# A change to a kernel

A Trainium2 kernel in Tile. Each change is traced through the code before it is run; then its result is given, and at the end why.

## The inputs

From the reference program:

~~~python
D_MODEL = 1024
BATCH = 1
SEQ = 512
DEPTH = 1
N_GROUPS_A = 8
GROUP_DIM_A = 64
WIDTH_A = N_GROUPS_A * GROUP_DIM_A
CHUNK = 128
N_HEADS_B = 8
HEAD_DIM_B = 64
WIDTH_B = N_HEADS_B * HEAD_DIM_B
MOBA_BLOCK = 256
MOBA_TOPK = 3
Q_BLOCK = 64
ROPE_THETA = 10000.0
D_FF = 2816
CONV_WIDTH = 3
DEEPNORM_ALPHA = (2.0 * DEPTH) ** 0.25
DEEPNORM_BETA = (8.0 * DEPTH) ** -0.25
LN_EPS = 1e-5
PROJ_WIDTH = 2 * WIDTH_A + 3 * WIDTH_B + 2 * D_MODEL
kernel_name = "hybrid_sgu_moba_convffn_deepnorm"
_first_inputs = setup_inputs
_narrow_inputs = setup_inputs
~~~

The reference program's inputs, by name, type and shape:

~~~text
x: float32 [1, 512, 1024]
w_in: float32 [1, 1024, 4608]
b_gate: float32 [1, 2048]
sgu_ln_g: float32 [1, 512]
sgu_ln_b: float32 [1, 512]
w_spatial: float32 [1, 8, 128, 128]
b_spatial: float32 [1, 8, 128]
w_branch_a: float32 [1, 512, 1024]
w_branch_b: float32 [1, 512, 1024]
w_out: float32 [1, 1024, 1024]
ln1_g: float32 [1, 1024]
ln1_b: float32 [1, 1024]
w_up: float32 [1, 1024, 5632]
conv_w: float32 [1, 3, 5632]
conv_b: float32 [1, 5632]
w_down: float32 [1, 2816, 1024]
ln2_g: float32 [1, 1024]
ln2_b: float32 [1, 1024]
~~~

## The kernel

This version passes the check below.

~~~python
from collections import deque
from contextlib import ExitStack
from functools import partial
import numpy as np
import concourse.bass as bass
import concourse.tile as tile
from concourse import mybir
from concourse._compat import with_exitstack
from concourse.masks import make_identity
F32 = mybir.dt.float32
F32R = mybir.dt.float32r
AF = mybir.ActivationFunctionType
ALU = mybir.AluOpType
AX = mybir.AxisListType
P = 128
S = 512
TT = S // P
D = 1024
KT = D // P
W = 512
NG = 8
NH = 8
HD = 64
HP = NH // 2
FF = 2816
NP = FF // P
ALPHA = float(2.0 ** 0.25)
EPS = 1e-5
THETA = 10000.0
CH = 1024
RAW_BUFS = 4
SPLIT_BUFS = 3
WAKE = 8
N_TOK = 5
C_GATE = 4 * N_TOK
C_BRANCH = C_GATE + 16
C_OUT = C_BRANCH + 8
C_UP = C_OUT + 8
C_DOWN = C_UP + 2 * NP
NQ = NP // 2
GROUPS = [(p, min(2, NQ - p)) for p in range(0, NQ, 2)]
TAIL = 3
NZ = 8
FIRST = [(w, g) for g in range(len(GROUPS))
         for w in (("B11", "Tq", "T3", "T2") if g < len(GROUPS) - 1 else ("T2", "B11", "T3", "Tq"))]
EARLY = {12: ("B21", 0), 16: ("B21", 1)}
LAST = [("B22", g) for g in range(TAIL, len(GROUPS))]
DOWN = []
for _n, _key in enumerate(FIRST):
    DOWN += [EARLY[_n], _key] if _n in EARLY else [_key]
DOWN += [("B21", g) for g in range(2, len(GROUPS))] + [("B22", g) for g in range(len(GROUPS))]
AT = {key: C_DOWN + i for i, key in enumerate(DOWN)}
N_CHUNKS = C_DOWN + len(DOWN)
PLAIN = {"B11": 0, "B12": 1, "B22": 2, "B21": 3}
SUMS = {"Tq": 0, "T3": 1, "T2": 2}
@with_exitstack
def decoder_layer(ctx: ExitStack, tc: tile.TileContext, wts, wd, xT, x, rope, wsp, par, sgu_gb, ln_gb, out):
    nc = tc.nc
    ctx.enter_context(tc.manual_schedule())
    const = ctx.enter_context(tc.tile_pool(name="const", bufs=1))
    big = ctx.enter_context(tc.tile_pool(name="big", bufs=18))
    ring = ctx.enter_context(tc.tile_pool(name="ring", bufs=SPLIT_BUFS))
    raws = ctx.enter_context(tc.tile_pool(name="raws", bufs=RAW_BUFS))
    t4 = ctx.enter_context(tc.tile_pool(name="t4", bufs=4))
    small = ctx.enter_context(tc.tile_pool(name="small", bufs=4))
    dram = ctx.enter_context(tc.tile_pool(name="dram", bufs=1, space=bass.MemoryType.DRAM))
    psum = ctx.enter_context(tc.tile_pool(name="psum", bufs=1, space=bass.MemoryType.PSUM))
    def unit(shape, dt, name):
        return big.tile(shape, dt, tag="u", name=name)
    def bank(i, name):
        return psum.tile([P, 512], F32, tag=f"bank{i}", name=name)
    def f32(ap):
        return ap.bitcast(F32)
    def split(hi, lo, src, sub=nc.vector):
        nc.scalar.activation(hi, src, AF.Copy)
        sub.tensor_sub(lo, src, f32(hi))
    fill = deque()
    def tick(n=1):
        for _ in range(min(n, len(fill))):
            fill.popleft()()
    def flush():
        tick(len(fill))
    prm = const.tile([P, 208], F32, name="prm")
    bg = prm[:, 0:16]
    bs = prm[:, 16:24]
    cw = prm[:, 24:24 + 132].rearrange("p (k f) -> p k f", k=3)
    cb = prm[:, 156:200]
    tabs = unit([P, 2, 4, 4, 64], F32, "tabs")
    sgb = tabs[:, 1].rearrange("p a b c -> p (a b c)")
    wt = unit([P, 2, NG, P], F32, "wt")
    raw, whl = {}, {}
    state = {"dma": 0, "split": 0}
    resident = set(range(C_OUT + 4, C_OUT + 8)) | {C_UP + 3} | {AT[key] for key in list(EARLY.values()) + LAST}
    with_chunk = {
        5: lambda: nc.sync.dma_start(tabs[:, 0], rope),
        8: lambda: nc.sync.dma_start(sgb, sgu_gb.partition_broadcast(P)),
        9: lambda: nc.sync.dma_start(wt[:, 0], wsp),
        10: lambda: nc.sync.dma_start(prm, par),
    }
    sums = dram.tile([3, P, NQ * 512], F32, name="sums")
    sum4 = dram.tile([2, P, NQ * 512], F32, name="sum4")
    fvs = dram.tile([NQ - NZ, P, 2, 3, 256], F32, name="fvs")
    x1s = dram.tile([2, P, 2 * D], F32, name="x1s")
    def source(i):
        if i < C_DOWN:
            return wts[i]
        w, g = DOWN[i - C_DOWN]
        p, n = GROUPS[g]
        at = wd[PLAIN[w]] if w in PLAIN else sums[SUMS[w]]
        return at[:, p * 512:(p + n) * 512]
    def issue(n):
        while state["dma"] < min(n, N_CHUNKS):
            i = state["dma"]
            raw[i] = raws.tile([P, CH], F32, tag="raw", name=f"raw{i}")
            if i == 0:
                for kk in range(2):
                    c = slice(kk * 512, (kk + 1) * 512)
                    nc.sync.dma_start(raw[i][:, c], wts[i][:, c])
            else:
                s = source(i)
                nc.sync.dma_start(raw[i][:, :s.shape[1]], s)
            if i in with_chunk:
                with_chunk[i]()
            state["dma"] += 1
    def split_to(n, sub=nc.vector):
        while state["split"] < min(n, N_CHUNKS):
            i = state["split"]
            issue(i + 1)
            if i in resident:
                t = unit([P, 2, CH], F32R, f"res{i}")
                h, l = t[:, 0], t[:, 1]
            else:
                h = ring.tile([P, CH], F32R, tag="wh", name=f"wh{i}")
                l = ring.tile([P, CH], F32R, tag="wl", name=f"wl{i}")
            n_c = source(i).shape[1]
            split(h[:, :n_c], l[:, :n_c], raw.pop(i)[:, :n_c], sub)
            whl[i] = (h, l)
            state["split"] += 1
            issue(i + 1 + RAW_BUFS)
    def chunk(i, ahead=3):
        split_to(i + ahead)
        return whl.pop(i)
    def mm3(ps, wh, wl, ah, al, w_moving, start, stop):
        if w_moving:
            nc.tensor.matmul(ps, ah, wh, start=start, stop=False)
            nc.tensor.matmul(ps, ah, wl, start=False, stop=False)
            nc.tensor.matmul(ps, al, wh, start=False, stop=stop)
        else:
            nc.tensor.matmul(ps, wh, ah, start=start, stop=False)
            nc.tensor.matmul(ps, wh, al, start=False, stop=False)
            nc.tensor.matmul(ps, wl, ah, start=False, stop=stop)
    def hl_tiles(name, n):
        ts = [unit([P, 2, 2, 512], F32R, f"{name}{i}") for i in range(n)]
        hi = lambda k: ts[k // 2][:, k % 2, 0]
        lo = lambda k: ts[k // 2][:, k % 2, 1]
        return ts, hi, lo
    ident = const.tile([P, P], F32, name="ident")
    make_identity(nc, ident)
    wake = bank(7, "wake")
    for i in range(WAKE):
        nc.tensor.matmul(wake[:, 0:P], ident, ident, start=True, stop=True)
    xs, xh, xl = hl_tiles("xT", KT // 2)
    xraw = [t4.tile([P, 2, 512], F32, tag="t4", name=f"xr{i}") for i in range(KT // 2)]
    nc.scalar.dma_start(xraw[0][:, 0], xT[:, 0])
    issue(1)
    nc.scalar.dma_start(xraw[0][:, 1], xT[:, 1])
    for i in range(1, KT // 2):
        nc.sync.dma_start(xraw[i], xT[:, 2 * i:2 * i + 2])
        issue(min(i + 1, RAW_BUFS))
    issue(RAW_BUFS)
    mask = const.tile([P, P], F32, name="mask")
    nc.gpsimd.memset(mask, 0.0)
    nc.gpsimd.affine_select(mask, mask, pattern=[[-1, P]], compare_op=ALU.is_ge, fill=-3.0e38,
                            base=0, channel_multiplier=1)
    mhalf = const.tile([P, TT], F32, name="mhalf")
    nc.gpsimd.memset(mhalf, -0.5)
    def first_splits():
        h = ring.tile([P, CH], F32R, tag="wh", name="wh0")
        l = ring.tile([P, CH], F32R, tag="wl", name="wl0")
        r = raw.pop(0)
        for kk in range(2):
            c = slice(kk * 512, (kk + 1) * 512)
            nc.scalar.activation(xh(kk), xraw[0][:, kk], AF.Copy)
            nc.vector.tensor_copy(h[:, c], r[:, c])
            nc.vector.tensor_sub(l[:, c], r[:, c], f32(h[:, c]))
            nc.vector.tensor_sub(xl(kk), xraw[0][:, kk], f32(xh(kk)))
        whl[0] = (h, l)
        state["split"] = 1
        issue(1 + RAW_BUFS)
    def proj_block(b, banks, hooks, done=None):
        for j in range(4):
            if b == 0:
                if j == 0:
                    first_splits()
                if j + 1 < 4:
                    split(xs[j + 1][:, :, 0], xs[j + 1][:, :, 1], xraw[j + 1])
            h, l = chunk(4 * b + j, 2 if b == 0 and j < 2 else 3)
            if j in hooks:
                hooks[j]()
            tok = lambda t: slice(t * P, (t + 1) * P)
            wc = lambda kk: slice(kk * 512, (kk + 1) * 512)
            if b == 0 and j == 0:
                for a, w in ((xh, h), (xh, l), (xl, h)):
                    for t in range(TT):
                        nc.tensor.matmul(banks[t], a(0)[:, tok(t)], w[:, wc(0)], start=(a is xh and w is h), stop=False)
            for i in range(2 * TT):
                kk, t = (i // TT, i % TT) if j < 3 else (i % 2, i // 2)
                k = 2 * j + kk
                if b == 0 and k == 0:
                    continue
                mm3(banks[t], h[:, wc(kk)], l[:, wc(kk)], xh(k)[:, tok(t)], xl(k)[:, tok(t)], True,
                    k == 0, k == KT - 1)
                tick()
                if k == KT - 1 and done:
                    done(t)
        flush()
    def whole(banks):
        return [((ps, 0, 512),) for ps in banks]
    def banks_of(name, ids):
        return [bank(i, f"{name}{t}") for t, i in enumerate(ids)]
    def rope_tile(ps, t, which, r, m):
        cosT, sinT = tabs[:, 0, 2 * which, t], tabs[:, 0, 2 * which + 1, t]
        pv, rv, mv = (z.rearrange("p (h d) -> p h d", h=NH) for z in (ps, r[:, t], m[:, t]))
        nc.vector.tensor_mul(mv[:, :, 0:32], pv[:, :, 32:64], sinT[:, None, 0:32].to_broadcast([P, NH, 32]))
        nc.vector.tensor_mul(mv[:, :, 32:64], pv[:, :, 0:32], sinT[:, None, 32:64].to_broadcast([P, NH, 32]))
        nc.vector.tensor_mul(rv, pv, cosT[:, None, :].to_broadcast([P, NH, HD]))
        nc.gpsimd.tensor_add(r[:, t], r[:, t], m[:, t])
    halves = ((slice(0, 64), slice(64, 128)), (slice(64, 128), slice(0, 64)))
    qs, kd, kl = [], [], []
    def put_q(z, tok):
        for (own, other), d in zip(halves, qs):
            nc.scalar.activation(d[own, :, tok], z[own], AF.Copy)
            nc.vector.tensor_sub(d[other, :, tok], z[own], f32(d[own, :, tok]))
    def put_k(z, tok):
        for (own, other), d, e in zip(halves, kd, kl):
            nc.scalar.activation(d[own, :, tok], z[own], AF.Copy)
            nc.vector.tensor_sub(e[own, :, tok], z[own], f32(d[own, :, tok]))
            nc.scalar.activation(d[other, :, tok], f32(d[own, :, tok]), AF.Copy)
            nc.vector.tensor_copy(e[other, :, tok], f32(e[own, :, tok]))
    def head_transpose(r, t, b, name, put):
        rv = r[:, t].rearrange("p (a k) -> p a k", a=HP)
        got = {}
        def one(hp):
            if hp == 0:
                got["ps"] = bank(b, name).rearrange("p (a k) -> p a k", a=HP)
            nc.tensor.transpose(got["ps"][:, hp], rv[:, hp], ident)
            if hp == HP - 1:
                nc.scalar.activation(rv, got["ps"], AF.Copy)
                put(rv, slice(t * P, (t + 1) * P))
        return [partial(one, hp) for hp in range(HP)]
    def rope_hooks(src, which, name, put, ids):
        r = unit([P, TT, 512], F32, f"{name}r")
        def ropes():
            m = unit([P, TT, 512], F32, f"{name}m")
            for t in range(TT):
                rope_tile(src[t], t, which, r, m)
        def transposes(ts):
            for t in ts:
                fill.extend(head_transpose(r, t, ids[t], f"{name}t{t}", put))
        return {0: ropes, 1: lambda: transposes((0, 1)), 2: lambda: transposes((2, 3))}
    units = [(hp, t) for hp in range(HP) for t in range(TT)]
    live, Y = {}, {}
    def qk(n, b0):
        hp, t = units[n]
        N = (t + 1) * P
        sc = [bank(b0 + s, f"s{n}_{s}") for s in range(2)]
        nm = small.tile([P, 2], F32, tag="nm", name=f"nm{n}")
        sm = small.tile([P, 2], F32, tag="sm", name=f"sm{n}")
        pr = t4.tile([P, 2, 512], F32, tag="t4", name=f"p{n}")
        def one():
            for s in range(2):
                q = qs[s][:, hp, t * P:(t + 1) * P]
                nc.tensor.matmul(sc[s][:, :N], q, kd[s][:, hp, :N], start=True, stop=False)
                nc.tensor.matmul(sc[s][:, :N], q, kl[s][:, hp, :N], start=False, stop=True)
            for s in range(2):
                nc.vector.tensor_add(sc[s][:, N - P:N], sc[s][:, N - P:N], mask)
                nc.vector.tensor_reduce(nm[:, s:s + 1], sc[s][:, :N], axis=AX.X, op=ALU.max, negate=True)
                nc.scalar.activation(pr[:, s, :N], sc[s][:, :N], AF.Exp, bias=nm[:, s:s + 1], accum_out=sm[:, s:s + 1])
            rc = small.tile([P, 2], F32, tag="rc", name=f"rc{n}")
            nc.vector.reciprocal(rc, sm)
            for s in range(2):
                nc.vector.tensor_scalar(pr[:, s, :N], pr[:, s, :N], rc[:, s:s + 1], None, op0=ALU.mult)
            live[n] = pr
        return [one]
    def pt(n, b0):
        hp, t = units[n]
        N = (t + 1) * P
        def one():
            ps, pr = [bank(b0 + s, f"tp{n}_{s}") for s in range(2)], live[n]
            tr = t4.tile([P, 2, 512], F32, tag="t4", name=f"pt{n}")
            for s in range(2):
                for k in range(t + 1):
                    c = slice(k * P, (k + 1) * P)
                    nc.tensor.transpose(ps[s][:, c], pr[:, s, c], ident)
                nc.scalar.activation(tr[:, s, :N], ps[s][:, :N], AF.Copy)
            live[n] = tr
        return [one]
    def av(n):
        hp, t = units[n]
        def one():
            if t == 0:
                Y[hp] = bank(2 + hp % 2, f"Y{hp}")
            tr = live.pop(n)
            for k in range(t + 1):
                for s in range(2):
                    nc.tensor.matmul(Y[hp][s * 64:s * 64 + 64, t * P:(t + 1) * P],
                                     v[:, k, (2 * hp + s) * 64:(2 * hp + s) * 64 + 64], tr[:, s, k * P:(k + 1) * P],
                                     start=(k == 0), stop=(k == t))
            if t == TT - 1:
                split(ybh(hp), ybl(hp), Y.pop(hp))
        return [one]
    kb = banks_of("k", (0, 1, 2, 3))
    proj_block(0, kb, {})
    kl.extend(unit([P, HP, S], F32R, f"kl{s}") for s in range(2))
    kd.extend(unit([P, HP, S], F32R, f"kd{s}") for s in range(2))
    qb = banks_of("q", (4, 5, 6, 7))
    proj_block(1, qb, rope_hooks(kb, 1, "k", put_k, (0, 1, 2, 3)))
    nc.gpsimd.affine_select(wt[:, 1], wt[:, 0], pattern=[[0, NG], [1, P]], compare_op=ALU.is_ge, fill=0.0,
                            base=0, channel_multiplier=-1)
    qs.extend(unit([P, HP, S], F32R, f"qs{s}") for s in range(2))
    va = banks_of("va", (0, 1, 2, 3))
    proj_block(2, va, rope_hooks(qb, 0, "q", put_q, (4, 5, 6, 7)))
    vg = unit([P, TT, W], F32, "vg")
    def v_norm():
        mv = small.tile([P, TT, 2], F32, tag="mv", name="mvA")
        rs = small.tile([P, TT], F32, tag="rs", name="rsA")
        for t in range(TT):
            nc.scalar.activation(vg[:, t], va[t], AF.Gelu)
            st = small.tile([P, 6], F32, tag="st", name=f"stA{t}")
            nc.vector.bn_stats(st, vg[:, t])
            nc.vector.bn_aggr(mv[:, t], st)
        nc.vector.tensor_scalar(rs, mv[:, :, 1], EPS, None, op0=ALU.add)
        nc.gpsimd.tensor_tensor(rs, rs, mhalf, op=ALU.pow)
        for t in range(TT):
            nc.vector.scalar_tensor_tensor(vg[:, t], vg[:, t], mv[:, t, 0:1], sgb[:, 0:W],
                                           op0=ALU.subtract, op1=ALU.mult)
            nc.vector.scalar_tensor_tensor(vg[:, t], vg[:, t], rs[:, t:t + 1], sgb[:, W:2 * W],
                                           op0=ALU.mult, op1=ALU.add)
    ua = banks_of("ua", (4, 5, 6, 7))
    proj_block(3, ua, {0: v_norm, 2: lambda: fill.extend(qk(0, 0)),
                       3: lambda: fill.extend([lambda: None] * 2 + pt(0, 2) + qk(1, 0))})
    u = unit([P, TT, W], F32, "u")
    ya, yah, yal = hl_tiles("yA", 2)
    def u_gelu():
        for t in range(TT):
            nc.scalar.activation(u[:, t], ua[t], AF.Gelu)
    def mix(i):
        ps = bank(4 + i, f"sg{i}")
        for a in range(2):
            g = 2 * i + a
            o = ps[:, a * 256:(a + 1) * 256].rearrange("p (c d) -> p c d", c=TT)
            nc.tensor.matmul(o, wt[:, 1, g], vg[:, :, g * 64:(g + 1) * 64], start=True, stop=True)
        for a in range(2):
            g = 2 * i + a
            o = ps[:, a * 256:(a + 1) * 256].rearrange("p (c d) -> p c d", c=TT)
            uu = u[:, :, g * 64:(g + 1) * 64]
            nc.vector.scalar_tensor_tensor(uu, o, bs[:, g:g + 1], uu, op0=ALU.add, op1=ALU.mult)
    yt = {}
    def ya_transpose(k, half):
        if half == 0:
            yt[k] = bank((4, 5, 6, 7)[k], f"yt{k}")
        for t in (2 * half, 2 * half + 1):
            nc.tensor.transpose(yt[k][:, t * P:(t + 1) * P], u[:, t, k * P:(k + 1) * P], ident)
        if half == 1:
            split(yah(k), yal(k), yt.pop(k))
    vb = banks_of("vb", (2, 3, 0, 1))
    v = unit([P, TT, W], F32, "v")
    def v_copy(t):
        if t < 2:
            nc.vector.tensor_copy(v[:, t], vb[t])
        else:
            nc.scalar.activation(v[:, t], vb[t], AF.Copy)
    proj_block(4, vb, {0: u_gelu, 1: lambda: fill.extend(partial(mix, i) for i in range(4)),
                       2: lambda: fill.extend(partial(ya_transpose, i // 2, i % 2) for i in range(8))}, v_copy)
    gt, yb = [], {}
    def yb_at(k, i):
        if k // 2 not in yb:
            yb[k // 2] = unit([P, 2, 2, 512], F32R, f"yB{k // 2}")
        return yb[k // 2][:, k % 2, i]
    ybh, ybl = (lambda k: yb_at(k, 0)), (lambda k: yb_at(k, 1))
    for n in range(16):
        h, l = chunk(C_GATE + n)
        ps = bank(n % 2, f"g{n}")
        slots = [[] for _ in range(KT)]
        if n < 13:
            slots[0] += qk(n + 2, 4)
        if n == 12:
            slots[6] += qk(15, 4)
        if n + 1 < 16:
            slots[3] += pt(n + 1, 6)
        slots[3] += av(n)
        for k in range(KT):
            mm3(ps, h[:, k * P:(k + 1) * P], l[:, k * P:(k + 1) * P], xh(k), xl(k), False, k == 0, k == KT - 1)
            for f in slots[k]:
                f()
        if n % 4 == 0:
            gt.append(unit([P, 4, 512], F32, f"gt{n // 4}"))
        nc.scalar.activation(gt[n // 4][:, n % 4], ps, AF.Identity, bias=bg[:, n:n + 1])
    xres = unit([P, 2, D], F32, "x01"), unit([P, 2, D], F32, "x23")
    def xt(t):
        return xres[t // 2][:, t % 2]
    lnp = unit([P, 2, D], F32, "lnp")
    mt, mh, ml = hl_tiles("m", KT // 2)
    for f in range(KT):
        h, l = chunk(C_BRANCH + f)
        ga, gb = gt[f // 4][:, f % 4], gt[2 + f // 4][:, f % 4]
        nc.scalar.activation(ga, ga, AF.Sigmoid)
        nc.scalar.activation(gb, gb, AF.Sigmoid)
        pa, pb = bank(4 + 2 * (f % 2), f"ba{f}"), bank(5 + 2 * (f % 2), f"bb{f}")
        for k in range(4):
            mm3(pa, h[:, k * P:(k + 1) * P], l[:, k * P:(k + 1) * P], yah(k), yal(k), False, k == 0, k == 3)
        for k in range(4):
            c = slice((4 + k) * P, (5 + k) * P)
            mm3(pb, h[:, c], l[:, c], ybh(k), ybl(k), False, k == 0, k == 3)
        nc.vector.tensor_mul(ga, pa, ga)
        nc.vector.tensor_mul(gb, pb, gb)
        nc.vector.tensor_add(ga, ga, gb)
        split(mh(f), ml(f), ga)
        if f == 2:
            for i in range(2):
                nc.gpsimd.dma_start(xres[i], x[:, 2 * i:2 * i + 2])
            nc.gpsimd.dma_start(lnp.rearrange("p a d -> p (a d)"), ln_gb[0].partition_broadcast(P))
    def tok_half(first, n_k, banks, ah, al, stop=True):
        for j in range(n_k // 2):
            h, l = chunk(first + j)
            for i in range(2 * TT):
                kk, t = (i // TT, i % TT) if 2 * j + 2 < n_k else (i % 2, i // 2)
                k = 2 * j + kk
                tok = slice(t * P, (t + 1) * P)
                for ps, lo, hi in banks[t]:
                    c = slice(kk * 512 + lo, kk * 512 + hi)
                    mm3(ps, h[:, c], l[:, c], ah(k)[:, tok], al(k)[:, tok], True, k == 0, stop and k == n_k - 1)
                tick()
    def residual(t, ps, lo, hi):
        nc.vector.scalar_tensor_tensor(xt(t)[:, lo:hi], xt(t)[:, lo:hi], ALPHA, ps, op0=ALU.mult, op1=ALU.add)
    def stats(t, st, i, lo, hi):
        nc.vector.bn_stats(st[:, i], xt(t)[:, lo:hi])
    def norm(t, st, i, quick):
        mv = small.tile([P, 2], F32, tag="mvl", name=f"mv{i}{t}")
        rs = small.tile([P, 1], F32, tag="rsl", name=f"rs{i}{t}")
        nc.vector.bn_aggr(mv, st.rearrange("p a b -> p (a b)"))
        nc.vector.tensor_scalar(rs, mv[:, 1:2], EPS, None, op0=ALU.add)
        nc.gpsimd.tensor_tensor(rs, rs, mhalf[:, 0:1], op=ALU.pow)
        halves = slice(0, 512), slice(512, 1024)
        for c in halves:
            nc.vector.scalar_tensor_tensor(xt(t)[:, c], xt(t)[:, c], mv[:, 0:1], lnp[:, 0, c],
                                           op0=ALU.subtract, op1=ALU.mult)
        for c in halves:
            if quick:
                nc.vector.scalar_tensor_tensor(xt(t)[:, c], xt(t)[:, c], rs, lnp[:, 1, c], op0=ALU.mult, op1=ALU.add)
            else:
                nc.scalar.activation(xt(t)[:, c], xt(t)[:, c], AF.Copy, scale=rs)
                nc.gpsimd.tensor_add(xt(t)[:, c], xt(t)[:, c], lnp[:, 1, c])
    b0 = banks_of("o0", (0, 1, 2, 3))
    tok_half(C_OUT, KT, whole(b0), mh, ml)
    split_to(C_OUT + 8)
    split_to(C_UP + 3, nc.gpsimd)
    sts = [small.tile([P, 2, 6], F32, tag="sts", name=f"st1{t}") for t in range(TT)]
    for t in range(TT):
        residual(t, b0[t], 0, 512)
        stats(t, sts[t], 0, 0, 512)
    res = [whl.pop(C_OUT + 4 + j) for j in range(4)]
    x1, x1h, x1l = hl_tiles("x1T", KT // 2)
    def x1_transpose(t):
        tok = slice(t * P, (t + 1) * P)
        got = {}
        def one(k):
            if k % 4 == 0:
                got["ps"] = bank(2 * (t % 2) + k // 4, f"xt{t}_{k // 4}").rearrange("p (b k) -> p b k", b=4)
            nc.tensor.transpose(got["ps"][:, k % 4], xt(t)[:, k * P:(k + 1) * P], ident)
            if k % 4 == 3:
                for i in (k // 2 - 1, k // 2):
                    b = 2 * (i % 2)
                    split(x1[i][:, :, 0, tok], x1[i][:, :, 1, tok], got["ps"][:, b:b + 2])
        fill.extend(partial(one, k) for k in range(KT))
    for t in range(TT):
        tok = slice(t * P, (t + 1) * P)
        ps = bank(4 + t, f"o1{t}")
        if t >= 2:
            x1_transpose(t - 2)
        for k in range(KT):
            h, l = res[k // 2]
            c = slice((k % 2) * 512, (k % 2) * 512 + 512)
            mm3(ps, h[:, c], l[:, c], mh(k)[:, tok], ml(k)[:, tok], True, k == 0, k == KT - 1)
            tick(2)
        flush()
        residual(t, ps, 512, 1024)
        stats(t, sts[t], 1, 512, 1024)
        norm(t, sts[t], 0, t >= 2)
    fu, fz, held = {}, [], {}
    def conv_ffn_tail(n, ps):
        p, odd = n // 2, n % 2
        ac = t4.tile([P, 2, 512], F32, tag="t4", name=f"cv{n}")
        fs = [s * NP + p + odd * NQ for s in range(2)]
        for s, f in enumerate(fs):
            nc.scalar.activation(ac[:, s], ps[s], AF.Identity, bias=cb[:, f:f + 1], scale=cw[:, 2, f:f + 1])
        for s, f in enumerate(fs):
            for tap, sh in ((1, 1), (0, 2)):
                nc.vector.scalar_tensor_tensor(ac[:, s, sh:], ps[s][:, :S - sh], cw[:, tap, f:f + 1], ac[:, s, sh:],
                                               op0=ALU.mult, op1=ALU.add)
        nc.scalar.activation(ac[:, 0], ac[:, 0], AF.Gelu)
        if not odd:
            held[p] = t4.tile([P, 4, 256], F32, tag="t4", name=f"sa{p}")
            nc.vector.tensor_mul(held[p][:, 2:4].rearrange("p a b -> p (a b)"), ac[:, 0], ac[:, 1])
            return
        if p < NZ:
            if p % 4 == 0:
                fz.append(unit([P, 4, 2, 256], F32, f"fz{p // 4}"))
            z = fz[p // 4][:, p % 4]
        else:
            z = ac[:, 1].rearrange("p (a b) -> p a b", a=2)
        sa = held.pop(p)
        def combine():
            nc.vector.tensor_mul(z.rearrange("p a b -> p (a b)"), ac[:, 0], ac[:, 1])
            nc.vector.tensor_sub(sa[:, 0], z[:, 0], sa[:, 2])
            nc.vector.tensor_add(sa[:, 1], sa[:, 3], sa[:, 0])
            nc.vector.tensor_sub(sa[:, 2], sa[:, 3], sa[:, 2])
            fu[p] = unit([P, 2, 4, 256], F32R, f"fu{p}")
            split(fu[p][:, 0], fu[p][:, 1], sa)
            if p >= NZ:
                return second
            return lambda: None
        def second():
            if p >= NZ:
                s4 = ac[:, 0, 0:256]
                nc.vector.tensor_sub(s4, sa[:, 1], z[:, 1])
                v2 = unit([P, 2, 3, 256], F32R, f"fvp{p}")
                split(v2[:, 0, 0:2], v2[:, 1, 0:2], z)
                split(v2[:, 0, 2], v2[:, 1, 2], s4)
                nc.sync.dma_start(fvs[p - NZ], f32(v2))
        if p == NQ - 1:
            return combine
        combine()()
    def up_banks(n):
        b = (4, 6, 0, 2)[n % 4]
        return [bank(b + s, f"up{n}_{s}") for s in range(2)]
    def up_part(ps, h, l, lo, hi):
        for k in range(KT):
            c = slice(k * P, (k + 1) * P)
            mm3(ps[:, lo:hi], h[:, c], l[:, c], x1h(k)[:, lo:hi], x1l(k)[:, lo:hi], False, k == 0, k == KT - 1)
            tick()
    stage = {}
    stage_at = {n: p for p, n in enumerate([2, 4] + list(range(3, 20, 2)))}
    stage_at = dict(zip(sorted(stage_at), range(NQ)))
    cols = lambda p: slice(p * 512, (p + 1) * 512)
    def stage_load(p):
        stage[p] = unit([P, 4, 512], F32, f"st{p}")
        nc.sync.dma_start(stage[p], wd[:, :, cols(p)].rearrange("a p c -> p a c"))
    def stage_add(p):
        s = stage[p]
        nc.vector.tensor_add(s[:, 0], s[:, 0], s[:, 1])
        nc.vector.tensor_add(s[:, 1], s[:, 1], s[:, 2])
        nc.vector.tensor_add(s[:, 2], s[:, 0], s[:, 2])
        nc.vector.tensor_add(s[:, 3], s[:, 2], s[:, 3])
    def stage_split(p):
        th = t4.tile([P, 2, 512], F32R, tag="t4", name=f"th{p}")
        split(th[:, 0], th[:, 1], stage[p][:, 3])
        stage[p] = stage[p], th
    def stage_store(p):
        s, th = stage.pop(p)
        nc.sync.dma_start(sums[:, :, cols(p)].rearrange("a p c -> p a c"), s[:, 0:3])
        nc.sync.dma_start(sum4[:, :, cols(p)].rearrange("a p c -> p a c"), f32(th))
    split_to(C_UP + 4, nc.gpsimd)
    first = [whl.pop(C_UP + i) for i in range(4)]
    up01 = [up_banks(0), up_banks(1)]
    for part in range(2):
        for j in range(2):
            for s in range(2):
                if part == 0 and s == 1 - j:
                    x1_transpose(2 + j)
                up_part(up01[j][s], *first[2 * j + s], part * 256, part * 256 + 256)
            flush()
            if part == 1 and j == 0:
                split_to(C_UP + 6)
                stage_load(0)
                conv_ffn_tail(0, up01[0])
    prev = up01[1]
    for n in range(2, NP):
        ps = up_banks(n)
        for s in range(2):
            up_part(ps[s], *chunk(C_UP + 2 * n + s), 0, S)
            if s == 0:
                if n - 2 in stage_at:
                    stage_store(stage_at[n - 2])
                if n == 3:
                    for i in range(2):
                        nc.sync.dma_start(x1s[i], xres[i].rearrange("p a d -> p (a d)"))
                if n + 1 in stage_at:
                    stage_load(stage_at[n + 1])
                conv_ffn_tail(n - 1, prev)
                if n - 1 in stage_at:
                    stage_split(stage_at[n - 1])
                if n in stage_at:
                    stage_add(stage_at[n])
        prev = ps
    split_to(C_DOWN + 3)
    combine_last = conv_ffn_tail(NP - 1, prev)
    acc = {"B11": banks_of("c1", (0, 1)), "Tq": banks_of("c5", (2, 3)), "T3": banks_of("c7", (4, 5)),
           "T2": banks_of("c6", (6, 7))}
    left = {"Tq": 0, "T2": 1, "T3": 2, "B11": 3}
    fvz, fvs4 = {}, {}
    def second_places(p):
        if p % 2 == 0:
            fvz[p // 2] = unit([P, 2, 2, 2, 256], F32R, f"fvz{p // 2}")
        if p % 4 == 0:
            fvs4[p // 4] = unit([P, 4, 2, 256], F32R, f"fvs{p // 4}")
        return fvz[p // 2][:, p % 2], fvs4[p // 4][:, p % 4]
    def second_operands(p):
        vz, vs = second_places(p)
        z = fz[p // 4][:, p % 4]
        s4 = t4.tile([P, 256], F32, tag="t4", name=f"s4_{p}")
        nc.vector.tensor_sub(s4, f32(fu[p][:, 0, 1]), z[:, 1])
        nc.vector.tensor_add(s4, f32(fu[p][:, 1, 1]), s4)
        split(vz[:, 0], vz[:, 1], z)
        split(vs[:, 0], vs[:, 1], s4)
    def load_fv(p):
        vz, vs = second_places(p)
        nc.gpsimd.dma_start(f32(vz), fvs[p - NZ, :, :, 0:2])
        nc.gpsimd.dma_start(f32(vs), fvs[p - NZ, :, :, 2])
    def second_half(w, p, hl, i):
        tok = slice(i * P, (i + 1) * P)
        if w == "B22":
            return fvs4[p // 4][:, p % 4, hl, tok]
        return fvz[p // 2][:, p % 2, hl, 1 if w == "B21" else 0, tok]
    def prod(ps, hl, kk, a, start, stop, lo=0, hi=512):
        c = slice(kk * 512 + lo, kk * 512 + hi)
        mm3(ps, hl[0][:, c], hl[1][:, c], a[0], a[1], True, start, stop)
    ring_order = [key for key in DOWN if AT[key] not in resident]
    def take(key):
        split_to(AT[key] + 1)
        n = ring_order.index(key)
        if n + 1 < len(ring_order):
            split_to(AT[ring_order[min(n + 2, len(ring_order) - 1)]] + 1)
        return whl.pop(AT[key])
    t4w = {}
    def load_t4(g):
        p0, np_ = GROUPS[g]
        if g < TAIL:
            t = unit([P, 2, CH], F32R, f"t4w{g}")
            t4w[g] = t[:, 0], t[:, 1]
        else:
            t4w[g] = [ring.tile([P, CH], F32R, tag=tag, name=f"t4{tag}{g}") for tag in ("wh", "wl")]
        for i in range(2):
            nc.gpsimd.dma_start(f32(t4w[g][i][:, :np_ * 512]), sum4[i, :, p0 * 512:(p0 + np_) * 512])
    cA, cB = slice(0, 512), slice(512, 1024)
    kept = {}
    def leave(w):
        if w == "B11":
            for i in range(2):
                nc.vector.tensor_sub(kept["T2"][:, i], kept["T2"][:, i], acc["B11"][i])
            for i in range(2):
                residual(2 + i, acc["B11"][i], 0, 512)
            return
        kept[w] = t4.tile([P, 2, 512], F32, tag="t4", name=f"kept{w}")
        for i in range(2):
            nc.scalar.activation(kept[w][:, i], acc[w][i], AF.Copy)
    seconds = (6, 8, 10, 12, 14, 16, 18, 19)
    for n, (w, g) in enumerate(FIRST):
        hl = take((w, g))
        if n == 3:
            combine_rest = combine_last()
        if n == 5:
            combine_rest()
        p0, np_ = GROUPS[g]
        for kk in range(np_):
            for i in range(2):
                a = [fu[p0 + kk][:, x, left[w], i * P:(i + 1) * P] for x in range(2)]
                prod(acc[w][i], hl, kk, a, p0 + kk == 0, p0 + kk == NQ - 1)
        if n in seconds:
            second_operands(seconds.index(n))
        if g == len(GROUPS) - 1:
            leave(w)
        if n == 15:
            xres = [None, unit([P, 2, D], F32, "x23b")]
            nc.gpsimd.dma_start(xres[1].rearrange("p a d -> p (a d)"), x1s[1])
        if n == 17:
            xres[0] = unit([P, 2, D], F32, "x01b")
            nc.gpsimd.dma_start(xres[0].rearrange("p a d -> p (a d)"), x1s[0])
        if n in (19, 20, 21):
            load_fv(NZ + n - 19)
    sts = [small.tile([P, 4, 6], F32, tag="sts2", name=f"st2{t}") for t in range(TT)]
    def stat(t, lo, hi):
        for i in range(lo // 256, hi // 256):
            stats(t, sts[t], i, 256 * i, 256 * i + 256)
    def first_half(i):
        residual(2 + i, kept["T2"][:, i], 512, 1024)
        nc.vector.tensor_sub(xt(2 + i)[:, cB], xt(2 + i)[:, cB], kept["Tq"][:, i])
    def other_half(i):
        uu, c7, c5 = (kept[w][:, i] for w in ("T2", "T3", "Tq"))
        nc.vector.tensor_sub(uu, uu, c7)
        nc.vector.scalar_tensor_tensor(xt(i)[:, cA], xt(i)[:, cA], ALPHA, uu, op0=ALU.mult, op1=ALU.subtract)
        nc.vector.tensor_sub(uu, uu, c5)
        residual(i, uu, 512, 1024)
        stat(i, 512, 1024)
    def second(w, g, hl, banks, tiles, first, last, lo=0, hi=512):
        p0, np_ = GROUPS[g]
        for kk in range(np_):
            p = p0 + kk
            for i in tiles:
                prod(banks[i], hl, kk, [second_half(w, p, x, i) for x in range(2)], p == first, p == last, lo, hi)
    def finish(t):
        norm(t, sts[t], 1, True)
        nc.sync.dma_start(out[t * P:(t + 1) * P, :], xt(t))
    G = len(GROUPS)
    head = range(TAIL)
    tail = range(TAIL, G)
    ps = banks_of("c2", (6, 7))
    for g in range(G):
        hl = take(("B21", g)) if g > 1 else whl.pop(AT["B21", g])
        second("B21", g, hl, ps, (0, 1), 0, NQ - 1)
        if g == 0:
            first_half(0)
            first_half(1)
            lnp = unit([P, 2, D], F32, "lnp2")
            nc.gpsimd.dma_start(lnp.rearrange("p a d -> p (a d)"), ln_gb[1].partition_broadcast(P))
        if g in (1, 2):
            other_half(g - 1)
            load_t4(g - 1)
    for i in range(2):
        nc.vector.tensor_add(xt(2 + i)[:, cA], xt(2 + i)[:, cA], ps[i])
        stat(2 + i, 0, 512)
    ps = banks_of("c3", (0, 1))
    for g in head:
        second("B22", g, take(("B22", g)), ps, (0, 1), 0, NQ - 1)
        split_to(AT["B22", TAIL + g] + 1)
        if g == 0:
            load_t4(2)
        load_t4(TAIL + g)
    res = [whl.pop(AT["B22", g]) for g in tail]
    for i in range(2):
        for g in tail:
            second("B22", g, res[g - TAIL], ps, (i,), 0, NQ - 1)
        nc.vector.tensor_sub(xt(2 + i)[:, cB], xt(2 + i)[:, cB], ps[i])
        stat(2 + i, 512, 1024)
        finish(2 + i)
    ps = banks_of("c4", (2, 3))
    for g in range(G):
        second("T4", g, t4w[g], ps, (0,), 0, NQ - 1)
    nc.vector.tensor_add(xt(0)[:, cA], xt(0)[:, cA], ps[0])
    stat(0, 0, 512)
    finish(0)
    for g in head:
        second("T4", g, t4w[g], ps, (1,), 0, 2 * TAIL - 1)
    nc.vector.tensor_add(xt(1)[:, cA], xt(1)[:, cA], ps[1])
    for a in range(2):
        lo, hi = 256 * a, 256 * a + 256
        pz = bank(4 + a, f"c4{a}")[:, 0:256]
        for g in tail:
            second("T4", g, t4w[g], {1: pz}, (1,), 2 * TAIL, NQ - 1, lo, hi)
        nc.vector.tensor_add(xt(1)[:, lo:hi], xt(1)[:, lo:hi], pz)
        stat(1, lo, hi)
    t = 1
    mv = small.tile([P, 2], F32, tag="mvl", name="mvz")
    rs = small.tile([P, 1], F32, tag="rsl", name="rsz")
    nc.vector.bn_aggr(mv, sts[t].rearrange("p a b -> p (a b)"))
    nc.vector.tensor_scalar(rs, mv[:, 1:2], EPS, None, op0=ALU.add)
    nc.gpsimd.tensor_tensor(rs, rs, mhalf[:, 0:1], op=ALU.pow)
    z = xt(t)
    parts = (slice(0, 512), nc.sync), (slice(512, D), nc.scalar)
    for c, _ in parts:
        nc.vector.scalar_tensor_tensor(z[:, c], z[:, c], mv[:, 0:1], lnp[:, 0, c], op0=ALU.subtract, op1=ALU.mult)
    for c, queue in parts:
        nc.vector.scalar_tensor_tensor(z[:, c], z[:, c], rs, lnp[:, 1, c], op0=ALU.mult, op1=ALU.add)
        queue.dma_start(out[t * P:(t + 1) * P, c], z[:, c])
def _rows(w, cols):
    K, n = w.shape
    return np.ascontiguousarray(w.reshape(K // P, P, n // cols, cols).transpose(2, 1, 0, 3))
def _tok_chunks(w):
    r = _rows(w, 512)
    nb, _, kt, _ = r.shape
    return r.reshape(nb, P, kt // 2, 2, 512).transpose(0, 2, 1, 3, 4).reshape(-1, P, CH)
def _feat_chunks(w):
    return _rows(w, P).reshape(-1, P, w.shape[0])
def _rope_tables():
    half = HD // 2
    inv = np.float32(THETA) ** (-np.arange(half, dtype=np.float32) / np.float32(half))
    ang = np.arange(S, dtype=np.float32)[:, None] * inv[None, :].astype(np.float32)
    cos, sin = np.cos(ang), np.sin(ang)
    cc = np.concatenate([cos, cos], 1)
    ss = np.concatenate([-sin, sin], 1)
    sc = np.float32(HD ** -0.5)
    t = np.stack([cc * sc, ss * sc, cc, ss]).astype(np.float32)
    return np.ascontiguousarray(t.reshape(4, TT, P, HD).transpose(2, 0, 1, 3))
def kernel(**inputs):
    import concourse.bacc as bacc
    from concourse.bass_utils import run_bass_kernel_spmd
    a = {k: np.asarray(v) for k, v in inputs.items()}
    w_in = a["w_in"][0]
    cuts = np.cumsum([0, W, W, W, W, W, D, D])
    uA, vA, qB, kB, vB, gA, gB = (w_in[:, cuts[i]:cuts[i + 1]] for i in range(7))
    up = a["w_up"][0]
    up = _feat_chunks(up).reshape(2, 2, NQ, P, CH).transpose(2, 1, 0, 3, 4).reshape(-1, P, CH)
    br = np.concatenate([_feat_chunks(a["w_branch_a"][0]), _feat_chunks(a["w_branch_b"][0])], axis=2)
    wts = np.concatenate([_tok_chunks(kB), _tok_chunks(qB), _tok_chunks(vA), _tok_chunks(uA), _tok_chunks(vB),
                          _feat_chunks(gA), _feat_chunks(gB), br, _tok_chunks(a["w_out"][0]), up])
    dn = a["w_down"][0].reshape(2, NQ, P, 2, 512).transpose(0, 3, 2, 1, 4).reshape(2, 2, P, NQ * 512)
    wd = np.stack([dn[0, 0], dn[0, 1], dn[1, 1], dn[1, 0]])
    x = a["x"][0]
    col = lambda v: v.reshape(-1, P).T
    par = np.concatenate([col(a["b_gate"][0]), a["b_spatial"][0].T,
                          *(col(a["conv_w"][0, k]) for k in range(3)), col(a["conv_b"][0]),
                          np.zeros((P, 8), np.float32)], axis=1)
    feeds = {
        "wts": wts,
        "wd": wd,
        "xT": x.T.reshape(KT, P, S).transpose(1, 0, 2),
        "x": x.reshape(TT, P, D).transpose(1, 0, 2),
        "rope": _rope_tables(),
        "wsp": a["w_spatial"][0].transpose(2, 0, 1),
        "par": par,
        "sgu_gb": np.concatenate([a["sgu_ln_g"][0], a["sgu_ln_b"][0]]),
        "ln_gb": np.stack([np.concatenate([a["ln1_g"][0], a["ln1_b"][0]]),
                           np.concatenate([a["ln2_g"][0], a["ln2_b"][0]])]),
    }
    feeds = {k: np.ascontiguousarray(v) for k, v in feeds.items()}
    nc = bacc.Bacc("TRN2", target_bir_lowering=False, num_devices=1)
    aps = [nc.dram_tensor(k, v.shape, mybir.dt.from_np(v.dtype), kind="ExternalInput").ap() for k, v in feeds.items()]
    o = nc.dram_tensor("y", (S, D), F32, kind="ExternalOutput").ap()
    with tile.TileContext(nc) as tc:
        decoder_layer(tc, *aps, o)
    r = run_bass_kernel_spmd(nc, [feeds], core_ids=[0])
    return r.results[0]["y"].reshape(1, S, D)
~~~

## The check

Each version is built for the chip and then run in the instruction-level simulator with its race detector on. The run must end, and the outputs must be finite and agree with the reference within bounds. A version can fail by a data race, a semaphore race, a deadlock, NaN or inf, wrong values, a read of memory that it has not written, or a refusal by the build. The simulator fills memory that was never written with NaN and refuses most reads of bytes that still belong to an earlier tile. Tile gives a tile its slot at its first write; tiles of one tag take their slots in the order in which the code first writes them, while other ready work may be reordered; a deadlock over slots is found when the kernel is built. The race detector takes semaphore waits and drains, with what follows from them, as order. Queue order serves between TensorE's matmuls and transposes, except in the row-tile case below; on another engine it does not order a compute instruction's write after an earlier compute instruction's read, whatever the distance. It also counts as data races, when nothing orders them, two engines on one PSUM bank and 32-partition quadrant, reads included; two matmuls from different row tiles of one tiling mode into one bank and quadrant; and two Pool instructions in which different Q7 cores both read or both write the same 16 partitions, the cores being counted from each operand's start partition. A wait on an engine's compute instruction covers its earlier compute instructions. Most reads of SBUF or PSUM bytes last written under another tensor's name are refused, padding included.

## Change 1, to the kernel above

~~~diff
--- before.py
+++ after.py
@@ -259,7 +259,7 @@
                 fill.extend(head_transpose(r, t, ids[t], f"{name}t{t}", put))
         return {0: ropes, 1: lambda: transposes((0, 1)), 2: lambda: transposes((2, 3))}
     units = [(hp, t) for hp in range(HP) for t in range(TT)]
-    live, Y = {}, {}
+    live, rows = {}, {}
     def qk(n, b0):
         hp, t = units[n]
         N = (t + 1) * P
@@ -286,8 +286,14 @@
         hp, t = units[n]
         N = (t + 1) * P
         def one():
-            ps, pr = [bank(b0 + s, f"tp{n}_{s}") for s in range(2)], live[n]
-            tr = t4.tile([P, 2, 512], F32, tag="t4", name=f"pt{n}")
+            ps, pr = [bank(b0 + s, f"tp{n}_{s}") for s in range(2)], live.pop(n)
+            if t == 0:
+                rows[hp] = unit([P, 2048], F32, f"pt{hp}")
+            if t < TT - 1:
+                o = t * (t + 1) * P
+                tr = rows[hp][:, o:o + 2 * N].rearrange("p (a b) -> p a b", a=2)
+            else:
+                tr = t4.tile([P, 2, 512], F32, tag="t4", name=f"pt{n}")
             for s in range(2):
                 for k in range(t + 1):
                     c = slice(k * P, (k + 1) * P)
@@ -295,19 +301,18 @@
                 nc.scalar.activation(tr[:, s, :N], ps[s][:, :N], AF.Copy)
             live[n] = tr
         return [one]
-    def av(n):
-        hp, t = units[n]
+    def av(hp):
         def one():
-            if t == 0:
-                Y[hp] = bank(2 + hp % 2, f"Y{hp}")
-            tr = live.pop(n)
-            for k in range(t + 1):
-                for s in range(2):
-                    nc.tensor.matmul(Y[hp][s * 64:s * 64 + 64, t * P:(t + 1) * P],
-                                     v[:, k, (2 * hp + s) * 64:(2 * hp + s) * 64 + 64], tr[:, s, k * P:(k + 1) * P],
-                                     start=(k == 0), stop=(k == t))
-            if t == TT - 1:
-                split(ybh(hp), ybl(hp), Y.pop(hp))
+            y = bank(2 + hp % 2, f"Y{hp}")
+            for t in range(TT):
+                tr = live.pop(hp * TT + t)
+                for k in range(t + 1):
+                    for s in range(2):
+                        nc.tensor.matmul(y[s * 64:s * 64 + 64, t * P:(t + 1) * P],
+                                         v[:, k, (2 * hp + s) * 64:(2 * hp + s) * 64 + 64], tr[:, s, k * P:(k + 1) * P],
+                                         start=(k == 0), stop=(k == t))
+            rows.pop(hp)
+            split(ybh(hp), ybl(hp), y)
         return [one]
     kb = banks_of("k", (0, 1, 2, 3))
     proj_block(0, kb, {})
@@ -388,7 +393,8 @@
             slots[6] += qk(15, 4)
         if n + 1 < 16:
             slots[3] += pt(n + 1, 6)
-        slots[3] += av(n)
+        if n % TT == TT - 1:
+            slots[3] += av(n // TT)
         for k in range(KT):
             mm3(ps, h[:, k * P:(k + 1) * P], l[:, k * P:(k + 1) * P], xh(k), xl(k), False, k == 0, k == KT - 1)
             for f in slots[k]:
~~~

### Trace

1. The diff, in order.
- `live, Y` becomes `live, rows`: host dictionaries only.
- `pt`: `live[n]` becomes `live.pop(n)`. At t == 0 a new `unit([P, 2048], F32, f"pt{hp}")` is named (pool `big`, tag `u`, 18 slots). For t < 3 `tr` is a slice of it; for t == 3 it stays a `t4` tile.
- `av`: now takes hp, names one bank (2 + hp % 2), runs all four t in one callback, then splits.
- Gate loop: `av(n // TT)` is called only at n = 3, 7, 11, 15.

2. Do the slices of `rows[hp]` overlap or overrun? `o = t * (t + 1) * P`: t = 0 gives 0..256 (2N = 256), t = 1 gives 256..768 (2N = 512), t = 2 gives 768..1536 (2N = 768). They are disjoint and inside 2048. Each is viewed as a=2 rows of N. The ScalarE copy writes `tr[:, s, :N]`, the whole slice, and `av` reads only `k * P` up to t, which is inside N. Columns 1536..2048 are never read. This closes.

3. Are the operands legal? `tr` is F32 in SBUF, as before. The output partitions s * 64 and v's 64 columns per head are unchanged. Each column region gets `start=(k == 0)`. The Trainium skill (PSUM page) says a first matmul clears the bits of the whole bank in its quadrants. Here group t finishes before group t + 1 starts on the same quadrants, and the s = 0 and s = 1 outputs sit in different quadrants, so no open sum loses its bits.

4. Is the bank free? `Y{hp}` uses bank 2 for hp = 0, 2 and bank 3 for hp = 1, 3. At n = 3 banks 2 and 3 last held vb0 and vb1, copied out in block 4. `Y2` at n = 11 follows the split of `Y0` at n = 3. No other gate-phase tile uses 2 or 3: gate sums use 0/1, `qk` 4/5, `pt` 6/7. Tile orders tiles of one tag.

5. Tag `t4`, 4 slots. At n = 2, `pt(3)` takes a t4 tile; `av(0)` reads it at n = 3. Around it live pr(n+1), pr(n+2) and the current `tr`: at most 4. For other t the tag is used less than before. This closes.

6. Tag `u`, 18 slots of 8 KiB. Which units live through the gate loop?
- `xT0..3`: read by every gate product to n = 15: 4.
- `kl0, kl1, kd0, kd1, qs0, qs1`: read by `qk` up to `qk(15)`, placed by `if n == 12: slots[6] += qk(15, 4)`: 6.
- `yA0, yA1`: written in block 4, read in the branch loop: 2.
- `v`: read to the last `av`: 1.
That is 13. `tabs`, `wt`, `vg`, `u` and the rope tiles have had their last reads by the end of block 4. Then `gt0..3` at the ends of n = 0, 4, 8, 12, and `yB0`, `yB1` from `ybh(0)` and `ybh(2)`. No resident chunk is split yet: at n = 15 `chunk` reaches C_BRANCH + 2, below C_OUT + 4.

7. Count for the old code. At n = 11: 13 + gt0..2 (3) + yB0 + yB1 (2) = 18, exactly full. `gt3` is written at the end of n = 12, after slot 6 has run `qk(15)` and the six q/k tiles are finished. So there is no spare slot before that point.

8. Count with the change, early trips. `pt(0)` in block 3, j = 3, writes `pt0`. At that time live: tabs or its successor, wt, xT 4, q/k 6, vg: 13; plus pt0 = 14. Then u 15, yA 17, v 18, with tabs' last reader, `v_norm`, at j = 0 of block 3, so tabs is free: 17. This fits. n = 3: 13 + gt0 + pt0 + pt1 = 16, then yB0 = 17 at worst. n = 7: 13 + gt0, gt1 + yB0 + pt1 + pt2 = 18. This fits exactly.

9. n = 11. Before slot 3: 13 + gt0..2 + yB0 + pt2 = 18. `slots[3] += pt(12, 6)` comes first, and (hp 3, t 0) writes `pt3`: a 19th unit. The only unit about to end is pt2, whose last readers are the matmuls of `av(2)`, called after `pt(12)` in the same slot. Could that wait be met? `av(2)` reads pt2 and the t4 tile of unit 11, none of which needs the copy into pt3, so PE could go on and free pt2. If the instructions of all engines together were kept strictly in code order this already stops; if only each engine is in order, pt3 takes pt2's slot.

10. Next in the same callback: `split(ybh(hp), ybl(hp), y)` for hp = 2 first-writes `yB1`. Live: 13 + gt0..2 + yB0 + pt3 = 18 and yB1 is the 19th. Who can release? xT ends at n = 15, v and pt3 at `av(3)` in n = 15, gt, yA and yB0 in the branch loop. Only the six q/k tiles are left, and all of them wait for `qk(15)` at n = 12.

11. Can `qk(15)` run before yB1 is written? Its scores go to banks 4/5, held by `qk(14)` until `nc.scalar.activation(pr[:, s, :N], ... AF.Exp ...)` has read them. That Exp is a ScalarE instruction traced after the ScalarE write `nc.scalar.activation(hi, src, AF.Copy)` into yB1. The kernel enters `tc.manual_schedule()`, and the Trainium skill (PSUM page) says ScalarE's queue is strict FIFO. With ScalarE in code order: yB1's write waits for `qk(15)`, `qk(15)` waits for `qk(14)`'s Exp, and that Exp stands behind yB1's write. This is a closed cycle. The one escape is a scheduler that lifts `qk(14)`'s Exp over the blocked copy; the printed lines do not show how far manual scheduling allows that.

12. Remaining places: `rows.pop(hp)` drops only a host reference, and the reads of `tr` are already traced. n = 15: q/k tiles are gone, 7 + gt 4 + yB 2 + pt3 = 14, fine. Later phases have no new unit.

13. Weighing. Slices, banks, accumulation and the `t4` tag are all in order, and the arithmetic is unchanged. The fault met is the slot demand of tag `u` at n = 11: one more live tile than 18, first for pt3, then for yB1, whose release lies behind work that stands behind the blocked write. The forecast is a slot deadlock found at build, with some doubt left for a scheduler that reorders ScalarE work past it.

Verdict before the run: it deadlocks (chance of passing: 14 in 100).

### Result

The version deadlocked.

~~~text
DeadlockException: Deadlock detected!
Tile raw38_1855 (needed by I-1856, InstDMACopy from kernel.py::121) is waiting for a slot of tag 'raw' of pool 'raws' (bufs=4); all of that tag's slots are held by raw34_1588, raw35_1648, raw36_1709, raw37_1773.
Tile yB1_1835 (needed by I-1836, InstActivation from kernel.py::75) is waiting for a slot of tag 'u' of pool 'big' (bufs=18); all of that tag's slots are held by gt0_1109, gt1_1376, gt2_1642, kd0_283, kd1_284, kl0_281, kl1_282, pt3_1809, qs0_485, qs1_486, v_874, xT0_101, xT1_102, xT2_103, xT3_104, yA0_868, yA1_869, yB0_1302.
Tile s15_0_1863 (needed by I-1911, InstMatmult from kernel.py::273) is waiting for a slot of tag 'bank4' of pool 'psum' (bufs=1); all of that tag's slots are held by s14_0_1858.
If the tiles on a line above must be live at the same time, raise bufs= for their tag or give some of them another tag.
  line 825, in kernel: with tile.TileContext(nc) as tc:
~~~

## Trying a fix

Steps 9 to 11 found it. `yB1_1835`, written by I-1836, finds all 18 `u` slots held, `pt3_1809` and the six q/k tiles among them. `s15_0_1863` waits on `s14_0_1858` in `bank4`, whose Exp stands behind that write; `raw38_1855` waits too.

~~~diff
--- before.py
+++ after.py
@@ -288,8 +288,8 @@
         def one():
             ps, pr = [bank(b0 + s, f"tp{n}_{s}") for s in range(2)], live.pop(n)
-            if t == 0:
+            if t == 1:
                 rows[hp] = unit([P, 2048], F32, f"pt{hp}")
-            if t < TT - 1:
-                o = t * (t + 1) * P
+            if 0 < t < TT - 1:
+                o = (t * (t + 1) - 2) * P
                 tr = rows[hp][:, o:o + 2 * N].rearrange("p (a b) -> p a b", a=2)
             else:
@@ -392,8 +392,8 @@
         if n == 12:
             slots[6] += qk(15, 4)
-        if n + 1 < 16:
-            slots[3] += pt(n + 1, 6)
         if n % TT == TT - 1:
             slots[3] += av(n // TT)
+        if n + 1 < 16:
+            slots[7 if n == 12 else 3] += pt(n + 1, 6)
         for k in range(KT):
             mm3(ps, h[:, k * P:(k + 1) * P], l[:, k * P:(k + 1) * P], xh(k), xl(k), False, k == 0, k == KT - 1)
~~~

With t = 0 in `t4`, `yB1` inherits the slot of `pt2` at n = 11, and `pt3` comes after `qk(15)`, which frees six units. Tag `u` peaks at 18. Tag `t4` is full at n = 3 with units 0, 3, 4 and 5, so `av` must run before `pt`; at n = 12 it holds 12 to 15. Row slices end at 1280. The risk is the exact fit of both tags. Chance of passing: 88 in 100.

The patched version passed the check.

The run confirms that both tags fit and that no second fault was hidden; it does not show that either hunk suffices alone, and the patched version was not run on a chip. That `av` must run before `pt` at n = 3 was too strong: the matmuls of `av(0)` need nothing from the copy of unit 4, so PE could free the tiles of units 0 and 3 while that copy waited, just as `pt3` got the slot of `pt2` in the failed build. The patch cures the fault and keeps one `av` per head pair. It gives up t = 0 of each `hp` in the shared row unit the old place of `pt(13)`, now slot 7 of n = 12, and the old order of `pt` before `av` at n = 3, 7 and 11. No other place needs mending.

## Why change 1 failed

The build's message shows the waits, and this rule decides the case: when all slots of a tag are held, a new tile gets one only when a holder is released, and that release must not depend on the waiting write, directly or through work queued behind it. Before the change the transposed probabilities lay in tag `t4`, not `u`, so at n = 11 the eighteenth `u` slot was open for `yB1`, and ScalarE could go on to the Exp that `qk(15)` needs.

On a chip. The build stops while the instructions are being ordered, so no program exists and nothing reaches a chip.

The trace in hindsight. The forecast was right. Steps 9 to 11 decided it, and they hold. Two doubts are settled. Step 9 left open whether the build stops already at `pt3`; it did not, since `pt3` holds a slot and `yB1` waits. Step 11 left open whether the scheduler lifts the Exp over the blocked copy; it did not. The `raws` queue behind the copy was not foreseen, but it follows from the same block. The patched version passed with the first write of `pt3` moved behind those of `yB1` and behind `qk(15)`, which agrees with the count of step 10.

To carry over. When a change puts a tile into a nearly full tag or keeps one there longer, recount the holders at each first write in code order, and check that the release needed does not depend on that write, through any chain of data, slots and engine queues.
